# Finer-grained output projection and store at the end of the last layer

A Trainium2 kernel in raw Bass, reviewed for correctness before it was run.

## The reference

~~~python
import math
import jax, jax.numpy as jnp
from jax import lax
import numpy as np
D_MODEL = 1024
BATCH = 1
SEQ = 512
DEPTH = 2
N_MIXERS = 3
N_HEADS = 8
HEAD_DIM = 128
WIDTH = N_HEADS * HEAD_DIM
ROPE_THETA = 10000.0
NORM_EPS = 1e-6
Q_BLOCK = 128
MOBA_BLOCK = 256
MOBA_TOPK = 3
MOBA_Q_CHUNK = 8
DIFF_SUB_DIM = HEAD_DIM // 2
DIFF_LAMBDA_STD = 0.1
kernel_name = "hybrid_moba_fox_diffattn_gated"
def _layers_of(kind):
    return len(range(kind, DEPTH, N_MIXERS))
def rms_norm(x, g):
    x32 = x.astype(jnp.float32)
    y = x32 * lax.rsqrt(jnp.mean(x32 * x32, axis=-1, keepdims=True) + NORM_EPS)
    return (y * g.astype(jnp.float32)).astype(x.dtype)
def rope_tables(seq, dim):
    inv = 1.0 / (ROPE_THETA ** (jnp.arange(0, dim, 2, dtype=jnp.float32) / dim))
    ang = jnp.arange(seq, dtype=jnp.float32)[:, None] * inv[None, :]
    return jnp.cos(ang), jnp.sin(ang)
def apply_rope(x, cos, sin):
    x32 = x.astype(jnp.float32)
    x1, x2 = jnp.split(x32, 2, axis=-1)
    out = jnp.concatenate([x1 * cos - x2 * sin, x2 * cos + x1 * sin], axis=-1)
    return out.astype(x.dtype)
def split_heads(t, n):
    b, s, _ = t.shape
    return t.reshape(b, s, n, -1).transpose(0, 2, 1, 3)
def merge_heads(t):
    b, h, s, d = t.shape
    return t.transpose(0, 2, 1, 3).reshape(b, s, h * d)
def gather_blocks(blocks, idx):
    return jax.vmap(jax.vmap(lambda bl, ix: bl[ix]))(blocks, idx)
def moba_attention(q, k, v):
    b, h, s, d = q.shape
    nb = -(-s // MOBA_BLOCK)
    pad = nb * MOBA_BLOCK - s
    kb = jnp.pad(k, ((0, 0), (0, 0), (0, pad), (0, 0))).reshape(b, h, nb, MOBA_BLOCK, d)
    vb = jnp.pad(v, ((0, 0), (0, 0), (0, pad), (0, 0))).reshape(b, h, nb, MOBA_BLOCK, d)
    topk = min(MOBA_TOPK, nb - 1)
    scale = d ** -0.5
    if topk > 0:
        k_mean = jnp.mean(kb.astype(jnp.float32), axis=3)
        gate = jnp.einsum('bhsd,bhnd->bhsn', q, k_mean.astype(q.dtype),
                          preferred_element_type=jnp.float32)
        q_blk = jnp.arange(s) // MOBA_BLOCK
        past = jnp.arange(nb)[None, :] < q_blk[:, None]
        gate = jnp.where(past, gate, -jnp.inf)
        _, sel = lax.top_k(gate, topk)
    def chunk(c):
        t0 = c * MOBA_Q_CHUNK
        qc = lax.dynamic_slice_in_dim(q, t0, MOBA_Q_CHUNK, axis=2)
        tq = t0 + jnp.arange(MOBA_Q_CHUNK)
        own = t0 // MOBA_BLOCK
        k_own = lax.dynamic_index_in_dim(kb, own, axis=2, keepdims=False)
        v_own = lax.dynamic_index_in_dim(vb, own, axis=2, keepdims=False)
        s_own = jnp.einsum('bhqd,bhkd->bhqk', qc, k_own,
                           preferred_element_type=jnp.float32) * scale
        kpos = own * MOBA_BLOCK + jnp.arange(MOBA_BLOCK)
        s_own = jnp.where(kpos[None, :] <= tq[:, None], s_own, -jnp.inf)
        if topk == 0:
            p_own = jax.nn.softmax(s_own, axis=-1)
            return jnp.einsum('bhqk,bhkd->bhqd', p_own.astype(v.dtype), v_own)
        sel_c = lax.dynamic_slice_in_dim(sel, t0, MOBA_Q_CHUNK, axis=2)
        k_sel = gather_blocks(kb, sel_c)
        v_sel = gather_blocks(vb, sel_c)
        s_sel = jnp.einsum('bhqd,bhqnkd->bhqnk', qc, k_sel,
                           preferred_element_type=jnp.float32) * scale
        valid = sel_c < own
        s_sel = jnp.where(valid[..., None], s_sel, -jnp.inf)
        s_sel = s_sel.reshape(b, h, MOBA_Q_CHUNK, topk * MOBA_BLOCK)
        p = jax.nn.softmax(jnp.concatenate([s_sel, s_own], axis=-1), axis=-1).astype(v.dtype)
        p_sel = p[..., :topk * MOBA_BLOCK].reshape(b, h, MOBA_Q_CHUNK, topk, MOBA_BLOCK)
        p_own = p[..., topk * MOBA_BLOCK:]
        return (jnp.einsum('bhqnk,bhqnkd->bhqd', p_sel, v_sel)
                + jnp.einsum('bhqk,bhkd->bhqd', p_own, v_own))
    outs = lax.map(chunk, jnp.arange(s // MOBA_Q_CHUNK))
    return outs.transpose(1, 2, 0, 3, 4).reshape(b, h, s, d)
def forgetting_attention(q, k, v, log_f):
    b, h, s, d = q.shape
    scale = d ** -0.5
    c = jnp.cumsum(log_f, axis=-1)
    kpos = jnp.arange(s)
    def block(i):
        t0 = i * Q_BLOCK
        qb = lax.dynamic_slice_in_dim(q, t0, Q_BLOCK, axis=2)
        cq = lax.dynamic_slice_in_dim(c, t0, Q_BLOCK, axis=2)
        tq = t0 + jnp.arange(Q_BLOCK)
        sc = (jnp.einsum('bhqd,bhkd->bhqk', qb, k, preferred_element_type=jnp.float32) * scale
              + (cq[..., :, None] - c[..., None, :]))
        sc = jnp.where(kpos[None, :] <= tq[:, None], sc, -jnp.inf)
        p = jax.nn.softmax(sc, axis=-1)
        return jnp.einsum('bhqk,bhkd->bhqd', p.astype(v.dtype), v)
    outs = lax.map(block, jnp.arange(s // Q_BLOCK))
    return outs.transpose(1, 2, 0, 3, 4).reshape(b, h, s, d)
def differential_attention(q1, q2, k1, k2, v, lam):
    b, h, s, d = q1.shape
    scale = d ** -0.5
    kpos = jnp.arange(s)
    def block(i):
        t0 = i * Q_BLOCK
        tq = t0 + jnp.arange(Q_BLOCK)
        mask = kpos[None, :] <= tq[:, None]
        qb1 = lax.dynamic_slice_in_dim(q1, t0, Q_BLOCK, axis=2)
        qb2 = lax.dynamic_slice_in_dim(q2, t0, Q_BLOCK, axis=2)
        s1 = jnp.einsum('bhqd,bhkd->bhqk', qb1, k1, preferred_element_type=jnp.float32) * scale
        s2 = jnp.einsum('bhqd,bhkd->bhqk', qb2, k2, preferred_element_type=jnp.float32) * scale
        p = (jax.nn.softmax(jnp.where(mask, s1, -jnp.inf), axis=-1)
             - lam * jax.nn.softmax(jnp.where(mask, s2, -jnp.inf), axis=-1))
        return jnp.einsum('bhqk,bhkd->bhqd', p.astype(v.dtype), v)
    outs = lax.map(block, jnp.arange(s // Q_BLOCK))
    return outs.transpose(1, 2, 0, 3, 4).reshape(b, h, s, v.shape[-1])
def setup_inputs(seed: int = 0) -> dict:
    key = jax.random.key(seed)
    ks = jax.random.split(key, 20)
    na, nbl, nc = _layers_of(0), _layers_of(1), _layers_of(2)
    f32 = jnp.float32
    w_in_scale = D_MODEL ** -0.5
    w_out_scale = WIDTH ** -0.5
    def gain(k, shape):
        return 1.0 + 0.02 * jax.random.normal(k, shape, f32)
    return {
        "x": jax.random.normal(ks[0], (BATCH, SEQ, D_MODEL), f32),
        "norm_g": gain(ks[1], (DEPTH, D_MODEL)),
        "w_out": jax.random.normal(ks[2], (DEPTH, WIDTH, D_MODEL), f32) * w_out_scale,
        "a_w_in": jax.random.normal(ks[3], (na, D_MODEL, 4 * WIDTH), f32) * w_in_scale,
        "a_q_norm": gain(ks[4], (na, HEAD_DIM)),
        "a_k_norm": gain(ks[5], (na, HEAD_DIM)),
        "b_w_in": jax.random.normal(ks[6], (nbl, D_MODEL, 4 * WIDTH + N_HEADS), f32) * w_in_scale,
        "b_f_bias": jax.random.uniform(ks[7], (nbl, N_HEADS), f32, minval=1.0, maxval=4.0),
        "b_q_norm": gain(ks[8], (nbl, HEAD_DIM)),
        "b_k_norm": gain(ks[9], (nbl, HEAD_DIM)),
        "c_w_in": jax.random.normal(ks[10], (nc, D_MODEL, 4 * WIDTH), f32) * w_in_scale,
        "c_q_norm": gain(ks[11], (nc, DIFF_SUB_DIM)),
        "c_k_norm": gain(ks[12], (nc, DIFF_SUB_DIM)),
        "c_lambda_q1": DIFF_LAMBDA_STD * jax.random.normal(ks[13], (nc, DIFF_SUB_DIM), f32),
        "c_lambda_k1": DIFF_LAMBDA_STD * jax.random.normal(ks[14], (nc, DIFF_SUB_DIM), f32),
        "c_lambda_q2": DIFF_LAMBDA_STD * jax.random.normal(ks[15], (nc, DIFF_SUB_DIM), f32),
        "c_lambda_k2": DIFF_LAMBDA_STD * jax.random.normal(ks[16], (nc, DIFF_SUB_DIM), f32),
        "c_subln": gain(ks[17], (nc, HEAD_DIM)),
    }
def reference(x, norm_g, w_out, a_w_in, a_q_norm, a_k_norm, b_w_in, b_f_bias, b_q_norm, b_k_norm,
              c_w_in, c_q_norm, c_k_norm, c_lambda_q1, c_lambda_k1, c_lambda_q2, c_lambda_k2, c_subln):
    b, s, _ = x.shape
    cos_h, sin_h = rope_tables(s, HEAD_DIM)
    cos_d, sin_d = rope_tables(s, DIFF_SUB_DIM)
    for i in range(DEPTH):
        kind = i % N_MIXERS
        j = i // N_MIXERS
        hdn = rms_norm(x, norm_g[i])
        if kind == 0:
            proj = hdn @ a_w_in[j]
            q, k, v, z = jnp.split(proj, 4, axis=-1)
            q = apply_rope(rms_norm(split_heads(q, N_HEADS), a_q_norm[j]), cos_h, sin_h)
            k = apply_rope(rms_norm(split_heads(k, N_HEADS), a_k_norm[j]), cos_h, sin_h)
            y = moba_attention(q, k, split_heads(v, N_HEADS))
        elif kind == 1:
            proj = hdn @ b_w_in[j]
            q, k, v, z = jnp.split(proj[..., :4 * WIDTH], 4, axis=-1)
            f_logit = (proj[..., 4 * WIDTH:] + b_f_bias[j]).astype(jnp.float32)
            log_f = jax.nn.log_sigmoid(f_logit).transpose(0, 2, 1)
            q = rms_norm(split_heads(q, N_HEADS), b_q_norm[j])
            k = rms_norm(split_heads(k, N_HEADS), b_k_norm[j])
            y = forgetting_attention(q, k, split_heads(v, N_HEADS), log_f)
        else:
            proj = hdn @ c_w_in[j]
            q, k, v, z = jnp.split(proj, 4, axis=-1)
            q = q.reshape(b, s, N_HEADS, 2, DIFF_SUB_DIM).transpose(0, 2, 3, 1, 4)
            k = k.reshape(b, s, N_HEADS, 2, DIFF_SUB_DIM).transpose(0, 2, 3, 1, 4)
            q = apply_rope(rms_norm(q, c_q_norm[j]), cos_d, sin_d)
            k = apply_rope(rms_norm(k, c_k_norm[j]), cos_d, sin_d)
            lambda_init = 0.8 - 0.6 * math.exp(-0.3 * i)
            lam = (jnp.exp(jnp.sum(c_lambda_q1[j] * c_lambda_k1[j]).astype(jnp.float32))
                   - jnp.exp(jnp.sum(c_lambda_q2[j] * c_lambda_k2[j]).astype(jnp.float32))
                   + lambda_init)
            y = differential_attention(q[:, :, 0], q[:, :, 1], k[:, :, 0], k[:, :, 1],
                                       split_heads(v, N_HEADS), lam)
            y = rms_norm(y, c_subln[j]) * (1.0 - lambda_init)
        y = merge_heads(y) * jax.nn.silu(z)
        x = x + y @ w_out[i]
    return x
_drawn_inputs = setup_inputs
def setup_inputs(seed=0):
    import zlib
    import numpy as np
    out = dict(_drawn_inputs(seed))
    spreads = {}
    factors = {'norm_g': 5.593, 'a_q_norm': 8.0, 'a_k_norm': 8.0, 'b_q_norm': 8.0, 'b_k_norm': 8.0}
    for name, (base, spread) in spreads.items():
        noise = np.random.default_rng([zlib.crc32(name.encode()), seed]).standard_normal(out[name].shape)
        drawn = base * np.exp(spread * noise) if base else spread * noise
        out[name] = __import__('jax').numpy.asarray(drawn.astype(out[name].dtype))
    for name, factor in factors.items():
        out[name] = (out[name] * factor).astype(out[name].dtype)
    return out
~~~

## The kernel before

This version passed the check below.

Parts that the change does not touch are left out, as marked.

~~~python
from contextlib import ExitStack
import concourse.bass as bass
import concourse.mybir as mybir
P = 128
SEQ = 512
DM = 1024
HEADS = 8
LAYERS = 2
TILES = SEQ // P
KC = DM // P
CH = SEQ // TILES * 4
OUT_CHUNKS = DM // CH
JOBS = HEADS + OUT_CHUNKS
WARM_UPS = 24
RAW = 4
EPS = 1e-6
SCALE = float(P) ** -0.5
MASKED = -3.0e38
TRI = sum(P * (t + 1) for t in range(TILES))
F32 = mybir.dt.float32
F32R = mybir.dt.float32r
BF16 = mybir.dt.bfloat16
ALU = mybir.AluOpType
ACT = mybir.ActivationFunctionType
AX = mybir.AxisListType
S_AT = {3: (3, 0), 2: (4, 0), 1: (5, 0), 0: (5, 256)}
T_ORDER = (3, 2, 1, 0)
PT_AT = {0: (3, 0), 1: (4, 0), 2: (5, 0), 3: (5, 256)}
P_COL = {t: sum(P * (u + 1) for u in range(t)) for t in range(TILES)}
PT_COL = {j: sum(SEQ - P * i for i in range(j)) for j in range(TILES)}
PT_GROUPS = ((0,), (1,), (2, 3))
def build_trunk(nc, x, norm_g, w_out, a_w_in, a_q_norm, a_k_norm, b_w_in, b_f_bias, b_q_norm,
                b_k_norm, rope_cos, rope_sin, out):
    with ExitStack() as ctx:
        def sb(name, shape, dt=F32):
            return ctx.enter_context(nc.sbuf_tensor(name, shape, dt))
        def sem(name):
            return ctx.enter_context(nc.semaphore(name))
# ... lines 39 to 44 left out
        with nc.sbuf_tensor("first_raw", [P, KC, CH], F32) as first_raw, \
             nc.sbuf_tensor("wf_raw", [P, KC, HEADS], F32) as wf_raw, \
             nc.sbuf_tensor("gains", [P, 2, P], F32) as gains, \
             nc.sbuf_tensor("xn_2", [P, DM], F32) as xn_2:
            pass
        yT_hi = sb("yT_hi", [P, HEADS, SEQ], F32R)
        yT_lo = sb("yT_lo", [P, HEADS, SEQ], F32R)
        qkn = sb("qkn", [P, TILES, 2, P])
        rot = sb("rot", [P, 2, 2, P])
# ... lines 54 to 83 left out
        banks = ctx.enter_context(nc.psum_tensor("banks", [P, 8, SEQ], F32))
        Z_BANK, QT_BANK, Y_BANK = 2, 6, 7
        LOGF_BANK, CUM_BANK = 3, 4
        x_in = [sem(f"x_in{t}") for t in range(TILES)]
        small_in = sem("small_in")
        tables_in = sem("tables_in")
        gain_in = [sem(f"gain_in{n}") for n in range(LAYERS)]
        qk_gain_in = sem("qk_gain_in")
        first_in = [sem(f"first_in{k}") for k in range(KC)]
        raw_in = [sem(f"raw_in{n}") for n in range(RAW)]
        out_saved = sem("out_saved")
        const_steps = sem("const_steps")
        consts_set = sem("consts_set")
# ... lines 97 to 132 left out
        z_done = sem("z_done")
        ez_set = sem("ez_set")
        ez1_set = sem("ez1_set")
        gate_set = sem("gate_set")
        o_done = sem("o_done")
        x_added = sem("x_added")
        f_done = sem("f_done")
        f_step = sem("f_step")
        f_act = sem("f_act")
        cum_done = sem("cum_done")
        wf_split = sem("wf_split")
        chi_set = sem("chi_set")
        c_set = sem("c_set")
        pick_set = sem("pick_set")
        block = ctx.enter_context(nc.Block())
        def wait(eng, s, n):
            if not isinstance(n, int) or n > 0:
                eng.wait_ge(s, n)
        def f32(ap):
            return ap.bitcast(F32)
        def bcast(ap, n):
            return ap.unsqueeze(1).broadcast_to([ap.shape[0], n, ap.shape[1]])
        def unit_bank(c, t):
            return QT_BANK if c == 0 and t == 3 else t
        def normed(layer, t):
            if layer == 0 and t == 2:
                return xn_2[:, :]
            if t == 0 or (layer == 1 and t % 2 == 0):
                return qkn[:, :, :, :].rearrange("p a b n -> p (a b n)")
            return probs[:, 0:DM]
        def heads_loop(eng, layer, first, period, last):
            first(layer)
            period(layer, 0, 0)
            with eng.Fori(0, HEADS // 2 - 1) as i:
                for s in range(2):
                    period(layer, 2 * i + 1 + s, 1 - s)
            last(layer)
        @block.sync
        def _(sp):
            w_in = (a_w_in, b_w_in)
            def load_job(layer, h, src_of):
                j = JOBS * layer + h
                for k in range(KC):
                    if not isinstance(j, int) or j > 1 or k >= RAW:
                        sp.wait_ge(wlo_set, KC * j + k - RAW + 1)
                    load_chunk(w_raw[:, k % RAW, :], src_of(k), raw_in[k % RAW])
            def load_chunk(dst, src, loaded):
                if len(src.shape) == 3:
                    dst = dst.rearrange("p (g n) -> p g n", n=P)
                sp.dma_start(dst, src).then_inc(loaded, 16)
            def load_first(ks):
                for k in ks:
                    load_chunk(first_raw[:, k, :], head_src(0, 0)(k), first_in[k])
            def head_src(layer, h):
                def src(k):
                    rows = w_in[layer][0, k * P:(k + 1) * P, 0:4 * DM].rearrange("p (g n) -> p g n", g=4)
                    return rows[:, :, bass.ds(h * P, P)]
                return src
            def out_src(layer, c):
                return lambda k: w_out[layer, k * P:(k + 1) * P, c * CH:(c + 1) * CH]
            def load_x(t):
                sp.dma_start(xs[:, t, :], x[0, t * P:(t + 1) * P, :]).then_inc(x_in[t], 16)
            def load_tables():
                for m in range(2):
                    sp.dma_start(gains[:, m, :], (a_q_norm, a_k_norm)[m][0].partition_broadcast(P)).then_inc(tables_in, 16)
                sp.dma_start(cos_t[:, :, 1, :], rope_cos.rearrange("(t p) n -> p t n", p=P)).then_inc(tables_in, 16)
                sp.dma_start(sin_t[:, :, 1, :], rope_sin.rearrange("(t p) n -> p t n", p=P)).then_inc(tables_in, 16)
            def load_forget():
                sp.dma_start(wf_raw[:, :, :], b_w_in[0, :, 4 * DM:].rearrange("(k p) n -> p k n", p=P)).then_inc(small_in, 16)
                sp.dma_start(fbias[:, :], b_f_bias[0].partition_broadcast(P)).then_inc(small_in, 16)
            load_x(0)
            sp.dma_start(gz[:, :, :].rearrange("p a n -> p (a n)"),
                         norm_g[0].partition_broadcast(P)).then_inc(gain_in[0], 16)
            load_first(range(0, 4))
            load_x(1)
            load_first(range(4, KC))
            load_x(2)
            load_tables()
            load_x(3)
            load_forget()
            load_job(0, 1, head_src(0, 1))
            for layer in range(LAYERS):
                with sp.Fori(0 if layer else 2, HEADS) as h:
                    load_job(layer, h, head_src(layer, h))
                for c in range(OUT_CHUNKS):
                    load_job(layer, HEADS + c, out_src(layer, c))
                if layer + 1 < LAYERS:
                    sp.wait_ge(ylo_set, HEADS * (layer + 1))
                    sp.dma_start(gz[:, :, :].rearrange("p a n -> p (a n)"),
                                 norm_g[layer + 1].partition_broadcast(P)).then_inc(gain_in[layer + 1], 16)
                    sp.dma_start(cos_t[:, 0, 0, :], b_q_norm[0].partition_broadcast(P)).then_inc(qk_gain_in, 16)
                    sp.dma_start(cos_t[:, 0, 1, :], b_k_norm[0].partition_broadcast(P)).then_inc(qk_gain_in, 16)
            for t in range(TILES):
                sp.wait_ge(x_added, TILES * OUT_CHUNKS * (LAYERS - 1) + TILES * (OUT_CHUNKS - 1) + t + 1)
                sp.dma_start(out[0, t * P:(t + 1) * P, :], xs[:, t, :]).then_inc(out_saved, 16)
            sp.wait_ge(out_saved, 16 * TILES)
        @block.tensor
        def _(pe):
            def three(dst, pairs, first, last):
                n = len(pairs)
                for m, ((ah, al), (bh, bl)) in enumerate(pairs):
                    pe.matmul(dst, ah, bh, start=first and m == 0, stop=False)
                    pe.matmul(dst, ah, bl, start=False, stop=False)
                    mm = pe.matmul(dst, al, bh, start=False, stop=last and m == n - 1)
                return mm
            def warm_up():
                for _ in range(WARM_UPS):
                    pe.transpose(banks[:, Y_BANK, 0:P], ident[:, :], ident[:, :])
            def turn_hidden(layer, t):
                n = TILES * layer + t
                buf = normed(layer, t)
                for half in range(2):
                    pe.wait_ge(xn_set, 2 * n + half + 1)
                    wait(pe, hTlo_set, 2 * (n - 1) + half + 1)
                    for k in range(4):
                        c = half * 4 + k
                        mm = pe.transpose(banks[:, QT_BANK + half, k * P:(k + 1) * P],
                                          buf[:, c * P:(c + 1) * P], ident[:, :])
                    mm.then_inc(hT_turned, 1)
            def qkv(layer, h, slot, t, halfway=None):
                a = TILES * (HEADS * layer + h) + t
                first_tile = isinstance(a, int) and a == 0
                if t == 0 and not first_tile:
                    wait(pe, wlo_set, KC * (JOBS * layer + h + 1))
                wait(pe, vlo_set, a - 1)
                for k in range(KC):
                    if k == KC // 2 and halfway:
                        halfway()
                    if isinstance(h, int) and h == 0 and k % 4 == 0:
                        pe.wait_ge(hTlo_set, 2 * (TILES * layer + t) + k // 4 + 1)
                    if first_tile:
                        pe.wait_ge(wlo_odd if k % 2 else wlo_set, k // 2 + 1 if k % 2 else k + 2)
                    mm = three(banks[:, t % 2, 0:3 * P],
                               [((hT_hi[:, k, t * P:(t + 1) * P], hT_lo[:, k, t * P:(t + 1) * P]),
                                 (w_hi[:, slot, k, 0:3 * P], w_lo[:, slot, k, 0:3 * P]))], k == 0, k == KC - 1)
                mm.then_inc(a_done, 1)
            def zproj(layer, h, slot):
                g = HEADS * layer + h
                wait(pe, gate_set, g)
                mm = three(banks[:, Z_BANK, :],
                           [((w_hi[:, slot, k, 3 * P:], w_lo[:, slot, k, 3 * P:]),
                             (hT_hi[:, k, :], hT_lo[:, k, :])) for k in range(KC)], True, True)
                mm.then_inc(z_done, 1)
            def turn_qk(layer, h):
                g = HEADS * layer + h
# ... lines 278 to 280 left out
                for m in range(2):
                    for t in range(TILES):
                        mm = pe.transpose(banks[:, QT_BANK + m, t * P:(t + 1) * P], qkn[:, t, m, :], ident[:, :])
                    mm.then_inc(qk_turned, 1)
            def scores(layer, h, s):
                g = HEADS * layer + h
# ... lines 287 to 291 left out
                for t in T_ORDER:
                    bank, col = S_AT[t]
                    w = P * (t + 1)
                    dst = banks[:, bank, col:col + w]
                    rows = slice(t * P, (t + 1) * P)
                    qh, ql = qkT_hi[:, 0, rows], qkT_lo[:, 0, rows]
                    kh, kl = qkT_hi[:, 1, 0:w], qkT_lo[:, 1, 0:w]
                    pe.matmul(dst, qh, kh, start=True, stop=False)
                    pe.matmul(dst, qh, kl, start=False, stop=False)
                    if layer == 1:
                        pe.matmul(dst, pick[:, s, :], crows[:, 0:w], start=False, stop=False)
                    mm = pe.matmul(dst, ql, kh, start=False, stop=True)
                    if t != 1:
                        mm.then_inc(s_done, 1)
            def turn_probs(layer, h):
                g = HEADS * layer + h
                pe.wait_ge(probs_set, TILES * (g + 1))
                for js in PT_GROUPS:
                    for j in js:
                        bank, col = PT_AT[j]
                        for t in range(j, TILES):
                            mm = pe.transpose(banks[:, bank, col + (t - j) * P:col + (t - j + 1) * P],
                                              probs[:, P_COL[t] + j * P:P_COL[t] + (j + 1) * P], ident[:, :])
                    mm.then_inc(p_turned, 1)
            def values(layer, h, s):
                g = HEADS * layer + h
                pe.wait_ge(pTlo_set, 3 * (g + 1))
                pe.wait_ge(vlo_set, TILES * (g + 1))
                wait(pe, qkTlo_set, 2 * (g + 1))
                parts = ((v_hi, pT_hi), (v_hi, pT_lo), (v_lo, pT_hi))
                work = [(0, *parts[0]), *((j, *ab) for j in range(1, TILES) for ab in parts),
                        (0, *parts[1]), (0, *parts[2])]
                for n, (j, a, b) in enumerate(work):
                    w = SEQ - j * P
                    mm = pe.matmul(banks[:, Y_BANK, j * P:SEQ], a[:, s, j, :], b[:, PT_COL[j]:PT_COL[j] + w],
                                   start=n == 0, stop=n == len(work) - 1)
                mm.then_inc(y_done, 1)
            def project(layer, c, t, ks, first, last):
                mm = three(banks[:, unit_bank(c, t), :],
                           [((yT_hi[:, k, t * P:(t + 1) * P], yT_lo[:, k, t * P:(t + 1) * P]),
                             (w_hi[:, c, k, :], w_lo[:, c, k, :])) for k in ks], first, last)
                if last:
                    mm.then_inc(o_done, 1)
            def logf():
                pe.wait_ge(wf_split, 2)
                for t in range(TILES):
                    mm = three(banks[:, LOGF_BANK, t * HEADS:(t + 1) * HEADS],
                               [((hT_hi[:, k, t * P:(t + 1) * P], hT_lo[:, k, t * P:(t + 1) * P]),
                                 (wf_hi[:, k, :], wf_lo[:, k, :])) for k in range(KC)], True, True)
                mm.then_inc(f_done, 1)
            def cumulate():
                pe.wait_ge(f_step, 4)
                pe.wait_ge(tri_set, 2)
                for t in range(TILES):
                    mm = pe.matmul(banks[0:HEADS, CUM_BANK, t * P:SEQ], flog[:, 3, t, :],
                                   sin_t[:, :, :, :].rearrange("p a b n -> p (a b n)")[:, 0:SEQ - t * P],
                                   start=t == 0, stop=t == TILES - 1)
                mm.then_inc(cum_done, 1)
            def first(layer):
                if layer == 0:
                    pe.wait_ge(consts_set, 1)
                    warm_up()
                    turn_hidden(layer, 0)
                    for t in range(TILES):
                        qkv(layer, 0, 0, t, (lambda: turn_hidden(layer, t + 1)) if t + 1 < TILES else None)
                else:
                    qkv(layer, 0, 0, 0)
                    turn_hidden(layer, TILES - 1)
# ... lines 360 to 376 left out
                turn_qk(layer, h + 1)
            def last(layer):
                g = HEADS * (layer + 1)
                u = TILES * OUT_CHUNKS * layer
                h = HEADS - 1
                pe.wait_ge(wlo_set, KC * (JOBS * layer + HEADS + 1))
                pe.wait_ge(ylo_set, g - 1)
                pe.wait_ge(vlo_set, TILES * g)
                project(layer, 0, 0, range(7), True, False)
                scores(layer, h, 1)
                project(layer, 0, 1, range(7), True, False)
                project(layer, 0, 3, range(5), True, False)
                turn_probs(layer, h)
                project(layer, 0, 3, range(5, 7), False, False)
                pe.wait_ge(gate_set, g)
                project(layer, 0, 2, range(3), True, False)
                values(layer, h, 1)
                project(layer, 0, 2, range(3, 7), False, False)
                pe.wait_ge(ylo_set, g)
                for t in range(TILES):
                    project(layer, 0, t, [h], False, True)
                pe.wait_ge(wlo_set, KC * (JOBS * layer + HEADS + 2))
                for t in range(TILES):
                    pe.wait_ge(x_added, u + 1 + t)
                    project(layer, 1, t, range(HEADS), True, True)
                    if layer + 1 < LAYERS and t >= 1:
                        turn_hidden(layer + 1, t - 1)
            for layer in range(LAYERS):
                heads_loop(pe, layer, first, period, last)
        @block.scalar
        def _(act):
            def split_w(layer, h, slot, ks):
                j = JOBS * layer + h
                for k in ks:
                    if k == 0:
                        if isinstance(h, int) and h < 2:
                            wait(act, o_done, TILES * (OUT_CHUNKS * (layer - 1) + h + 1))
                        else:
                            wait(act, z_done, HEADS * layer + h - 1)
                    raw = w_raw[:, k % RAW, :]
                    if isinstance(j, int) and j == 0:
                        raw = first_raw[:, k, :]
                        act.wait_ge(first_in[k], 16)
                    else:
                        act.wait_ge(raw_in[k % RAW], 16 * (2 * (j - 1) + k // RAW + 1))
                    act.activation(w_hi[:, slot, k, :], raw, ACT.Copy).then_inc(whi_set, 1)
            def square_x(layer, t):
                n = TILES * layer + t
                if layer == 0:
                    act.wait_ge(x_in[t], 16)
                else:
                    act.wait_ge(x_added, TILES * OUT_CHUNKS * layer - TILES + t + 1)
                act.activation(hT_hi[:, :, t * P:(t + 1) * P], xs[:, t, :].rearrange("p (k n) -> p k n", k=KC),
                               ACT.Square, scale=DM ** -0.5, accum_out=ssx[:, t, 0:1]).then_inc(xsq_set, 1)
            def split_hidden(layer, t):
                n = TILES * layer + t
                for half in range(2):
                    act.wait_ge(hT_turned, 2 * n + half + 1)
                    act.activation(hT_hi[:, 4 * half:4 * half + 4, t * P:(t + 1) * P],
                                   banks[:, QT_BANK + half, :].rearrange("p (k n) -> p k n", k=4),
                                   ACT.Copy).then_inc(hThi_set, 1)
            def read_qkv(layer, h, s, t):
# ... lines 439 to 447 left out
            def split_qk(layer, h):
                g = HEADS * layer + h
                for m in range(2):
                    act.wait_ge(qk_turned, 2 * g + m + 1)
                    act.activation(qkT_hi[:, m, :], banks[:, QT_BANK + m, :], ACT.Copy).then_inc(qkThi_set, 1)
            def exps(layer, h):
                g = HEADS * layer + h
                wait(act, p_turned, 3 * g)
                for n, t in enumerate(T_ORDER):
                    bank, col = S_AT[t]
                    w = P * (t + 1)
                    act.wait_ge(max_set, TILES * g + (n + 1 if n < 2 else TILES))
                    act.activation(probs[:, P_COL[t]:P_COL[t] + w], banks[:, bank, col:col + w], ACT.Exp,
                                   bias=negmax[:, t:t + 1], accum_out=rowsum[:, t:t + 1]).then_inc(exp_set, 1)
            def split_probs(layer, h):
                g = HEADS * layer + h
                for n, js in enumerate(PT_GROUPS):
                    w = sum(SEQ - j * P for j in js)
                    c = PT_COL[js[0]]
                    act.wait_ge(p_turned, 3 * g + n + 1)
                    act.activation(pT_hi[:, c:c + w], banks[:, PT_AT[js[0]][0], 0:w], ACT.Copy).then_inc(pThi_set, 1)
            def split_y(layer, h):
                g = HEADS * layer + h
                act.wait_ge(y_gated, g + 1)
                act.activation(yT_hi[:, bass.ds(h, 1), :].rearrange("p a n -> p (a n)"), gz[:, 1, :],
                               ACT.Copy).then_inc(yhi_set, 1)
            def exp_z(layer, h):
# ... lines 475 to 478 left out
            def first(layer):
                if layer == 0:
# ... lines 481 to 488 left out
                    for t in range(TILES):
# ... lines 490 to 494 left out
                        if t + 1 < TILES:
                            split_w(layer, 1, 1, (2 * t, 2 * t + 1))
                        else:
                            act.wait_ge(small_in, 32)
                            act.activation(wf_hi[:, :, :], wf_raw[:, :, :], ACT.Copy).then_inc(wf_split, 1)
                else:
                    read_qkv(layer, 0, 0, 0)
                    split_hidden(layer, TILES - 1)
# ... lines 503 to 547 left out
        def _(dve):
            def norm_x(layer, t):
# ... lines 550 to 552 left out
                dve.wait_ge(gain_in[layer], 16)
                wait(dve, hT_turned, 2 * (n - 1) if layer or t == 3 else 0)
                for half in range(2):
                    cols = slice(half * DM // 2, (half + 1) * DM // 2)
# ... lines 557 to 582 left out
            def rot_steps(layer, h, t):
                return 3 * (TILES * h + t) if layer == 0 else 3 * TILES * HEADS + TILES * h + t
            def read_qkv(layer, h, s, t):
                a = TILES * (HEADS * layer + h) + t
# ... lines 587 to 590 left out
                if layer == 0:
                    dve.tensor_tensor(rot[:, 0], qk, cos_t[:, t], ALU.mult).then_inc(rot_set, 1)
                    swapped = banks[:, t % 2, 0:2 * P].rearrange("p (m a n) -> p m a n", m=2, a=2)[:, :, ::-1, :]
                    dve.tensor_tensor(rot[:, 1].rearrange("p m (a n) -> p m a n", a=2), swapped,
                                      sin_t[:, t].rearrange("p m (a n) -> p m a n", a=2), ALU.mult).then_inc(rot_set, 1)
                else:
                    dve.tensor_tensor(rot[:, 0], qk, cos_t[:, 0], ALU.mult).then_inc(rot_set, 1)
                dve.tensor_tensor(v_lo[:, s, t, :], banks[:, t % 2, 2 * P:3 * P], f32(v_hi[:, s, t, :]),
                                  ALU.subtract).then_inc(vlo_set, 1)
                if layer == 0:
                    dve.wait_ge(rot_set, r + 2)
                    dve.tensor_tensor(rot[:, 0], rot[:, 0], rot[:, 1], ALU.add).then_inc(rot_set, 1)
            def norm_qk(layer, h, t):
                a = TILES * (HEADS * layer + h) + t
                dve.wait_ge(rot_set, rot_steps(layer, h, t) + (3 if layer == 0 else 1))
                dve.wait_ge(rstd_set, a + 1)
                for m in range(2):
                    last = dve.tensor_scalar(qkn[:, t, m, :], rot[:, 0, m, :], rstd[:, t % 2, m:m + 1], None, ALU.mult)
                last.then_inc(qkn_set, 1)
            def split_qk(layer, h):
                g = HEADS * layer + h
                for m in range(2):
                    dve.wait_ge(qkThi_set, 2 * g + m + 1)
                    dve.tensor_tensor(qkT_lo[:, m, :], banks[:, QT_BANK + m, :], f32(qkT_hi[:, m, :]),
                                      ALU.subtract).then_inc(qkTlo_set, 1)
            def maxima(layer, h):
                g = HEADS * layer + h
                def mask_tile(n):
                    t = T_ORDER[n]
                    bank, col = S_AT[t]
                    block_at = banks[:, bank, col + P * t:col + P * (t + 1)]
                    dve.wait_ge(s_done, 3 * g + min(n, 2) + 1)
                    dve.tensor_tensor(block_at, block_at, mask[:, :], ALU.add).then_inc(mask_added, 1)
                wait(dve, exp_set, TILES * g)
                mask_tile(0)
                for n, t in enumerate(T_ORDER):
                    bank, col = S_AT[t]
                    if n + 1 < TILES:
                        mask_tile(n + 1)
                    dve.wait_ge(mask_added, TILES * g + n + 1)
                    dve.tensor_reduce(negmax[:, t:t + 1], banks[:, bank, col:col + P * (t + 1)], AX.X, ALU.max,
                                      negate=True).then_inc(max_set, 1)
            def normalise(layer, h):
                g = HEADS * layer + h
                for n, t in enumerate(T_ORDER):
                    dve.wait_ge(exp_set, TILES * g + n + 1)
                    dve.reciprocal(rinv[:, t:t + 1], rowsum[:, t:t + 1]).then_inc(rinv_set, 1)
                for n, t in enumerate(T_ORDER):
                    p = probs[:, P_COL[t]:P_COL[t] + P * (t + 1)]
                    dve.wait_ge(rinv_set, TILES * g + n + 1)
                    dve.tensor_scalar(p, p, rinv[:, t:t + 1], None, ALU.mult).then_inc(probs_set, 1)
            def split_probs(layer, h):
                g = HEADS * layer + h
                for n, js in enumerate(PT_GROUPS):
                    w = sum(SEQ - j * P for j in js)
                    c = PT_COL[js[0]]
# ... lines 647 to 649 left out
            def gate_y(layer, h):
# ... lines 651 to 655 left out
                row = bass.ds(h, 1)
                dve.tensor_tensor(yT_lo[:, row, :].rearrange("p a n -> p (a n)"), gz[:, 1, :],
                                  f32(yT_hi[:, row, :].rearrange("p a n -> p (a n)")),
                                  ALU.subtract).then_inc(ylo_set, 1)
            def silu(layer, h):
                g = HEADS * layer + h
                dve.wait_ge(ez_set, g + 1)
                dve.tensor_scalar(gz[:, 0, :], gz[:, 0, :], 1.0, None, ALU.add).then_inc(ez1_set, 1)
            def silu_part(layer, h, n):
                g = HEADS * layer + h
                part = gz[:, 0, n * P:(n + 1) * P]
                if n == 0:
                    dve.wait_ge(ez1_set, 5 * g + 1)
                dve.reciprocal(part, part).then_inc(ez1_set, 1)
                if n == 3:
                    dve.wait_ge(ez1_set, 5 * g + 5)
                    wait(dve, ylo_set, g)
                    dve.tensor_tensor(gz[:, 1, :], banks[:, Z_BANK, :], gz[:, 0, :], ALU.mult).then_inc(gate_set, 1)
            def set_pick(h, s):
                wait(dve, s_done, 3 * (HEADS + h - 1))
                dve.tensor_scalar(pick[:, s, :], ident[:, :], 0.0, onehot[:, bass.ds(h, 1)],
                                  ALU.mult, ALU.add).then_inc(pick_set, 1)
            def add_unit(layer, u):
                c, t = divmod(u, TILES)
                n = TILES * OUT_CHUNKS * layer + u
                dve.wait_ge(o_done, n + 1)
                part = xs[:, t, c * CH:(c + 1) * CH]
                dve.tensor_tensor(part, banks[:, unit_bank(c, t), :], part, ALU.add).then_inc(x_added, 1)
            def log_sigmoid():
                f, e, ln, lf = (flog[:, n] for n in range(4))
                dve.wait_ge(f_done, 1)
                dve.tensor_tensor(f, banks[:, LOGF_BANK, 0:TILES * HEADS].rearrange("p (t h) -> p t h", t=TILES),
                                  bcast(fbias[:, :], TILES), ALU.add).then_inc(f_step, 1)
                dve.wait_ge(f_step, 1)
                dve.scalar_tensor_tensor(out=e, in0=f, scalar=-1.0, in1=f, op0=ALU.mult,
                                         op1=ALU.max).then_inc(f_step, 1)
                dve.wait_ge(f_act, 1)
                dve.tensor_scalar(e, e, 1.0, None, ALU.add).then_inc(f_step, 1)
                dve.wait_ge(f_act, 2)
                dve.scalar_tensor_tensor(out=lf, in0=f, scalar=0.0, in1=ln, op0=ALU.min,
                                         op1=ALU.subtract).then_inc(f_step, 1)
            def first(layer):
                if layer == 0:
                    norm_x(layer, 0)
                    split_w_odd((1,))
                    split_hidden(layer, 0)
                    split_w_odd((3,))
                    norm_x(layer, 1)
                    split_w_odd((5, 7))
                    split_hidden(layer, 1)
                    norm_x(layer, 2)
                    rope_tables()
                    split_hidden(layer, 2)
# ... lines 709 to 719 left out
                    dve.tensor_tensor(wf_lo[:, :, :], wf_raw[:, :, :], f32(wf_hi[:, :, :]),
                                      ALU.subtract).then_inc(wf_split, 1)
                else:
                    dve.wait_ge(qk_gain_in, 32)
                    dve.tensor_scalar(cos_t[:, 0, 0, :], cos_t[:, 0, 0, :], SCALE, None, ALU.mult).then_inc(tables_set, 1)
# ... lines 725 to 747 left out
                read_qkv(layer, h + 1, 1 - s, 1)
                silu_part(layer, h, 1)
                norm_qk(layer, h + 1, 1)
                silu_part(layer, h, 2)
                split_probs(layer, h)
                silu_part(layer, h, 3)
                read_qkv(layer, h + 1, 1 - s, 2)
                norm_qk(layer, h + 1, 2)
                read_qkv(layer, h + 1, 1 - s, 3)
                gate_y(layer, h)
                norm_qk(layer, h + 1, 3)
                if layer == 1:
                    set_pick(h + 1, 1 - s)
                split_qk(layer, h + 1)
            def last(layer):
                h = HEADS - 1
                silu(layer, h)
                maxima(layer, h)
                silu_part(layer, h, 0)
                normalise(layer, h)
                for n in range(1, 4):
                    silu_part(layer, h, n)
                split_probs(layer, h)
                gate_y(layer, h)
                for u in range(TILES * OUT_CHUNKS):
                    add_unit(layer, u)
                    t = u - TILES
                    if layer + 1 < LAYERS and t >= 0:
                        norm_x(layer + 1, t)
                        if t >= 1:
                            split_hidden(layer + 1, t - 1)
            for layer in range(LAYERS):
                heads_loop(dve, layer, first, period, last)
        @block.gpsimd
        def _(pool):
            def split_w(layer, h, slot, ks, by=1):
                j = JOBS * layer + h
                for k in ks:
                    wait(pool, whi_set, KC * j + k + 1)
                    raw = first_raw[:, k, :] if isinstance(j, int) and j == 0 else w_raw[:, k % RAW, :]
                    pool.tensor_tensor(w_lo[:, slot, k, :], raw, f32(w_hi[:, slot, k, :]),
                                       ALU.subtract).then_inc(wlo_set, by)
            def rstd_x(layer, t):
                n = TILES * layer + t
                pool.wait_ge(xsq_set, n + 1)
                pool.tensor_tensor(msx[:, t:t + 1], ssx[:, t, 0:1], eps[:, 0:1], ALU.add).then_inc(xms_set, 1)
                pool.wait_ge(xms_set, n + 1)
                pool.tensor_tensor(ssx[:, t, 1:2], msx[:, t:t + 1], power[:, 0:1],
                                   ALU.pow).then_inc(xrs_set, 1)
            def rstd_qk(layer, h, t):
                a = TILES * (HEADS * layer + h) + t
                pool.wait_ge(ssq_set, a + 1)
                wait(pool, qkn_set, a - 1)
                pool.tensor_tensor(msq[:, t % 2, :], ssq[:, t % 2, :], eps[:, :], ALU.add).then_inc(msq_set, 1)
                pool.wait_ge(msq_set, a + 1)
                pool.tensor_tensor(rstd[:, t % 2, :], msq[:, t % 2, :], power[:, :], ALU.pow).then_inc(rstd_set, 1)
# ... lines 804 to 820 left out
            def first(layer):
                if layer == 0:
# ... lines 823 to 832 left out
                    rstd_x(layer, 3)
                else:
                    tri = sin_t[:, :, :, :].rearrange("p a b n -> p (a b n)")[:, 0:SEQ]
                    pool.wait_ge(qkn_set, TILES * HEADS)
# ... lines 837 to 853 left out
            def last(layer):
                split_w(layer, HEADS + 1, 1, range(KC))
                if layer + 1 < LAYERS:
                    for t in range(TILES):
                        split_w(layer + 1, 0, 0, (2 * t, 2 * t + 1))
                        rstd_x(layer + 1, t)
            for layer in range(LAYERS):
                heads_loop(pool, layer, first, period, last)
_INS = ["x", "norm_g", "w_out", "a_w_in", "a_q_norm", "a_k_norm", "b_w_in", "b_f_bias", "b_q_norm", "b_k_norm"]
_OUT = ((1, SEQ, DM), "float32")
def rope_constants():
# ... lines 865 to 869 left out
    assert cos.shape == (SEQ, half)
    return np.concatenate([cos, cos], 1), np.concatenate([-sin, sin], 1)
def kernel(**inputs):
    import numpy as np
# ... lines 874 to 879 left out
    for name, a in given.items():
        arrays[f"in_{name}_dram"] = a
        args.append(nc.dram_tensor(f"in_{name}_dram", a.shape, mybir.dt.from_np(a.dtype), kind="ExternalInput").ap())
    shape, dtype = _OUT
    args.append(nc.dram_tensor("out_0_dram", shape, mybir.dt.from_np(np.dtype(dtype)), kind="ExternalOutput").ap())
    build_trunk(nc, *args)
    r = run_bass_kernel_spmd(nc, [arrays], core_ids=[0])
    return r.results[0]["out_0_dram"]
~~~

## The change

The tail of the kernel is shortened by storing each piece of the result as soon as its residual add is done, instead of storing whole 1024-column rows once both column chunks are finished. A shared list, `out_parts`, names the PSUM bank, row tile and columns of every piece. Its last unit is cut into two 256-column halves in two banks, so the add and store of the first half overlap the matmuls of the second. The vector and sync engines walk this list in the last layer, and the tensor engine takes its last two parts from it; layer 0 keeps its old path.

~~~diff
--- before.py
+++ after.py
@@ -153,8 +153,12 @@
         def bcast(ap, n):
             return ap.unsqueeze(1).broadcast_to([ap.shape[0], n, ap.shape[1]])
         def unit_bank(c, t):
             return QT_BANK if c == 0 and t == 3 else t
+        out_parts = [(unit_bank(c, t), t, slice(c * CH, (c + 1) * CH)) for c in range(OUT_CHUNKS) for t in range(TILES)]
+        bank, t, cols = out_parts.pop()
+        out_parts += [(bank, t, slice(cols.start, cols.start + CH // 2)),
+                      (QT_BANK, t, slice(cols.start + CH // 2, cols.stop))]
         def normed(layer, t):
             if layer == 0 and t == 2:
                 return xn_2[:, :]
             if t == 0 or (layer == 1 and t % 2 == 0):
@@ -221,12 +225,12 @@
                     sp.dma_start(gz[:, :, :].rearrange("p a n -> p (a n)"),
                                  norm_g[layer + 1].partition_broadcast(P)).then_inc(gain_in[layer + 1], 16)
                     sp.dma_start(cos_t[:, 0, 0, :], b_q_norm[0].partition_broadcast(P)).then_inc(qk_gain_in, 16)
                     sp.dma_start(cos_t[:, 0, 1, :], b_k_norm[0].partition_broadcast(P)).then_inc(qk_gain_in, 16)
-            for t in range(TILES):
-                sp.wait_ge(x_added, TILES * OUT_CHUNKS * (LAYERS - 1) + TILES * (OUT_CHUNKS - 1) + t + 1)
-                sp.dma_start(out[0, t * P:(t + 1) * P, :], xs[:, t, :]).then_inc(out_saved, 16)
-            sp.wait_ge(out_saved, 16 * TILES)
+            for n, (_, t, cols) in enumerate(out_parts):
+                sp.wait_ge(x_added, TILES * OUT_CHUNKS * (LAYERS - 1) + n + 1)
+                sp.dma_start(out[0, t * P:(t + 1) * P, cols], xs[:, t, cols]).then_inc(out_saved, 16)
+            sp.wait_ge(out_saved, 16 * len(out_parts))
         @block.tensor
         def _(pe):
             def three(dst, pairs, first, last):
                 n = len(pairs)
@@ -331,8 +335,14 @@
                            [((yT_hi[:, k, t * P:(t + 1) * P], yT_lo[:, k, t * P:(t + 1) * P]),
                              (w_hi[:, c, k, :], w_lo[:, c, k, :])) for k in ks], first, last)
                 if last:
                     mm.then_inc(o_done, 1)
+            def project_part(bank, t, cols):
+                w = slice(cols.start - CH, cols.stop - CH)
+                mm = three(banks[:, bank, 0:w.stop - w.start],
+                           [((yT_hi[:, k, t * P:(t + 1) * P], yT_lo[:, k, t * P:(t + 1) * P]),
+                             (w_hi[:, 1, k, w], w_lo[:, 1, k, w])) for k in range(HEADS)], True, True)
+                mm.then_inc(o_done, 1)
             def logf():
                 pe.wait_ge(wf_split, 2)
                 for t in range(TILES):
                     mm = three(banks[:, LOGF_BANK, t * HEADS:(t + 1) * HEADS],
@@ -397,9 +407,13 @@
                     project(layer, 0, t, [h], False, True)
                 pe.wait_ge(wlo_set, KC * (JOBS * layer + HEADS + 2))
                 for t in range(TILES):
                     pe.wait_ge(x_added, u + 1 + t)
-                    project(layer, 1, t, range(HEADS), True, True)
+                    if layer + 1 == LAYERS and t == TILES - 1:
+                        for part in out_parts[-2:]:
+                            project_part(*part)
+                    else:
+                        project(layer, 1, t, range(HEADS), True, True)
                     if layer + 1 < LAYERS and t >= 1:
                         turn_hidden(layer + 1, t - 1)
             for layer in range(LAYERS):
                 heads_loop(pe, layer, first, period, last)
@@ -680,8 +694,12 @@
                 n = TILES * OUT_CHUNKS * layer + u
                 dve.wait_ge(o_done, n + 1)
                 part = xs[:, t, c * CH:(c + 1) * CH]
                 dve.tensor_tensor(part, banks[:, unit_bank(c, t), :], part, ALU.add).then_inc(x_added, 1)
+            def add_part(n, bank, t, cols):
+                dve.wait_ge(o_done, TILES * OUT_CHUNKS * (LAYERS - 1) + n + 1)
+                dve.tensor_tensor(xs[:, t, cols], banks[:, bank, 0:cols.stop - cols.start], xs[:, t, cols],
+                                  ALU.add).then_inc(x_added, 1)
             def log_sigmoid():
                 f, e, ln, lf = (flog[:, n] for n in range(4))
                 dve.wait_ge(f_done, 1)
                 dve.tensor_tensor(f, banks[:, LOGF_BANK, 0:TILES * HEADS].rearrange("p (t h) -> p t h", t=TILES),
@@ -768,12 +786,16 @@
                 for n in range(1, 4):
                     silu_part(layer, h, n)
                 split_probs(layer, h)
                 gate_y(layer, h)
+                if layer + 1 == LAYERS:
+                    for n, part in enumerate(out_parts):
+                        add_part(n, *part)
+                    return
                 for u in range(TILES * OUT_CHUNKS):
                     add_unit(layer, u)
                     t = u - TILES
-                    if layer + 1 < LAYERS and t >= 0:
+                    if t >= 0:
                         norm_x(layer + 1, t)
                         if t >= 1:
                             split_hidden(layer + 1, t - 1)
             for layer in range(LAYERS):
~~~

## The check

The check is the build for the chip, then a run in the instruction-level simulator with its race detector on. The run must end, and the outputs must be finite and agree with the reference within bounds. The ways it can end:

A. it passes
B. a data race: two accesses to the same memory (SBUF, PSUM or DRAM) that nothing orders, a PSUM bank conflict among them
C. a semaphore race: a wait that different increments can meet, or an increment or clear that is not ordered with a wait and can change what the wait sees
D. deadlock or hang: instructions wait on each other for ever, whether the build finds the cycle, the simulator stops, or the run times out
E. NaN or inf turns up in an output or on the way
F. wrong values: finite, but they differ from the reference by more than the check allows
G. a read of memory that was never written or still holds another tile's data, or an access out of bounds
H. the build refuses the kernel: no space, an operand or instruction that the hardware rules do not allow, or a check of the builder such as low-precision accumulation
I. the chip stops the program with an error

## The review, before the run

**The list.** With `CH` = 512, `OUT_CHUNKS` = 2 and `TILES` = 4, the comprehension gives eight entries. The popped one is bank 3, tile 3, columns 512:1024. It is replaced by (3, 3, 512:768) and (6, 3, 768:1024), which makes nine parts. The first seven match the old units in order, bank and columns, including bank 6 for c=0, t=3. The new function-level names `bank`, `t` and `cols` are shadowed by locals or parameters wherever the nested functions shown use them.

**o_done.** Layer 0 leaves 8. In layer 1 the closing `project(layer, 0, t, [h], False, True)` calls bring it to 12. Three c=1 projects bring it to 15, and the two `project_part` calls to 16 and 17. `add_part` waits for `8 + n + 1` with n = 0..8, so 9..17, in the order PE produces them. PE is the only incrementer.

**x_added.** DVE adds 8 in layer 0 and 9 in layer 1. SP waits for 9..17 in list order. PE's waits `u + 1 + t` are 9..12, all met by c=0 adds, which still come first. There is no cycle: the c=0 adds need only o_done 9..12, which PE signals before these waits.

**out_saved.** There are nine DMAs of 16 each and one wait for `16 * len(out_parts)` = 144. Only the full total is awaited, so sharing the semaphore is harmless.

**Bank 6, the place that deserves the least trust.** The second half reuses the bank that held c=0, t=3. Its reader is `add_part` for n = 3, which takes x_added to 12. Before either half, PE executes `pe.wait_ge(x_added, u + 1 + t)` with u = 8 and t = 3, which is 12. The read has therefore finished before the overwrite. The earlier Q/K readers of bank 6 were already ordered before the c=0 project.

**Bank 3.** The old code wrote this bank at the same point. `values` waits for `pTlo_set` before this, so the probability reads are over. While PE fills bank 6, DVE reads bank 3, and these are different banks. While PE fills bank 3, DVE can at most be reading banks 0..2.

**Accumulation.** Each half calls `three(..., True, True)`, so its first matmul has `start=True` and its last has `stop=True`. The PSUM page of the Trainium skill says that a start clears written-bits over the whole bank. The halves are in different banks and no open group shares either one. DVE reads exactly the 256 columns written.

**Shapes and operands.** `w = slice(cols.start - CH, cols.stop - CH)` gives 0:256 and 256:512, applied to slot 1, which `project(layer, 1, ...)` also used. `wlo_set` is awaited just before the loop. Destination and moving operand are both 256 wide; existing matmuls of this kind already use other widths, such as 384 and 512. The sum over k has the same order per element, so the numerics do not move.

**xs.** A store of `xs[:, t, cols]` can run while DVE adds into other columns of the same row. The byte ranges are disjoint, and each store waits for the add of its own columns. No later write touches stored columns. Layer 1's `norm_x` and squares finished reading xs long before.

**DRAM.** Stores to one row tile now interleave: columns 0:512 and 512:1024 of the same 128 rows, unordered with each other. They share no element. A race check by bounding interval would object, but the kernel already relies on strided precision in SBUF: `hT_hi` slices for tile t are read while those for t+1 are written.

**DVE `last`.** The early `return` fires only for the final layer, after `gate_y`. Dropping `layer + 1 < LAYERS` from the condition is safe because only layer 0 reaches that loop. Layer 0 still calls `add_unit` eight times, so ACT's squares see the counts they expect.

**Uninitialised reads.** None were found: every PSUM column read and every xs column stored has been written.

Chances: A 93%, B 3%, C 1%, D 1%, E 0.3%, F 0.7%, G 0.3%, H 0.5%, I 0.2%.

Forecast: A.

## The result

The version passed the check.

## Which parts matter

Each of these was run through the same check:

- the change without its part at lines 225 to 228 (from `for t in range(TILES):`) of the kernel before: failed with a data race ("RaceCondition: Single-core race (core 0) / WRITE(xs) without proper synchronization with prior op READ(xs) that updates out_saved to 64, but this WRITE only waited on out_saved >= 0. The prior op is SDMA packets on HWDGE queue of SP (qSPDynamicHW) engines 0,1,2,3,4,5,6,7,8,9,10,11,12,13,14,15 (#177 on engine 0). / Prior Instruction I-302 :  SP DMACopy wait:S[x_added]>=16 out=[dt.float32@out_0_dram_set+393216:[[1024, 128], [1, 1024]]] in=[dt.float32@xs_set+3072:[[4096, 128], [1, 1024]]] queue=qSPDynamicHW mode=Copy oob_is_err=True cce_op=AluOpType.bypass ")

## Why

The version passed, so no pair of accesses in the new tail was reported unordered. One variant was run, and it shows that the new SP loop is needed.

**Store waits.** The new list has nine parts, so in the last layer DVE raises `x_added` from 8 to 17. The new SP loop waits `TILES * OUT_CHUNKS * (LAYERS - 1) + n + 1`, which is 9 to 17, and stores `xs[:, t, cols]`. Each store therefore waits for the add of its own columns.

With the old SP loop kept, the waits are 13, 14, 15 and 16, and each store takes a whole 1024-column row. The first three still match: parts n = 4, 5 and 6 are the second chunk of tiles 0, 1 and 2.

The fourth does not. Count 16 is now reached by part n = 7, which covers tile 3, columns 512:768. The add to columns 768:1024 is the seventeenth, and the store is already allowed to read them.

The report fits this, though it does not name the writing instruction. The DMA waits `S[x_added]>=16`, reads 1024 columns from `xs_set+3072` (tile 3) and raises `out_saved` to 64. The WRITE(xs) conflicts with it and had waited only on `out_saved >= 0`. The old wait still had a reachable value; it had stopped meaning that the row was finished.

**Stores overlapping adds.** In the passing version a store of one column range may overlap a DVE add to another range of the same row. Two stores also write different columns of the same output rows with no order between them. The element sets are disjoint, and the pass shows that the detector did not object.

**Bank 6.** The second half goes to `QT_BANK`, which earlier held c=0, t=3. DVE's read of that unit is part n = 3 and takes `x_added` to 12. PE runs `pe.wait_ge(x_added, u + 1 + t)` with u = 8 and t = 3, again 12, before either half. Without that wait the half could overwrite a sum not yet added (not run).

**Two banks for two halves.** DVE may read the first half in bank 3 as soon as `o_done` reaches 16, while PE still computes the second half. Had both halves shared bank 3, that read could have met PE writes in the same bank; the PSUM page of the Trainium skill calls this a collision even at disjoint columns (not run). Each half also opens its own accumulation group, so in separate banks neither start clears the other's written-bits.

**Producer and consumer counts.** PE signals `o_done` up to 17 and DVE waits for 9 to 17 in the same order. The order agrees: DVE follows `out_parts`, PE's old loops produce the first seven units in that list's order, and PE takes the last two from `out_parts[-2:]`. PE's waits on `x_added` stop at 12, and the add that reaches 12 waits for `o_done` 12, signalled earlier in PE's code, so these waits form no cycle.

**Numbers.** `w` selects 0:256 and 256:512 of weight slot 1. The k loop and the order of the three products are unchanged for each element.

The evidence does not isolate the PE or DVE parts: neither was left out alone. It also does not show whether the change saves time.

## On a chip

No run on a chip is shown, so speed and the real overlap of the shorter stores stay open. The PSUM page of the Trainium skill says the chip raises an error on a same bank and quadrant collision instead of stalling; by the code the two halves use banks 3 and 6, and bank 6 is reused only after `x_added` reaches 12, so no collision is expected there.

## The review in hindsight

The forecast was right. The deciding step was counting nine parts and matching waits 9 to 17 against DVE's nine adds on both `o_done` and `x_added`; the variant with the old SP loop failed exactly because wait 16 no longer meant the last add. The bank 6 argument, value 12 before either half, also holds by the code.

One weakness is real. The review closed the DRAM doubt about interleaved column stores by analogy with SBUF slices, which does not prove how DRAM ranges are compared; the pass, not that argument, settled it.

## What to carry to other kernels

When one unit of work is split, recount every wait on the semaphore that its completion raises, in every engine. An old threshold can still be reached and yet name an earlier piece: here 16 meant the whole row before the split and only three quarters of it after. Narrow the consumer's access to the piece its count proves done. When the pieces are meant to overlap, put them in different PSUM banks and check who last read or wrote each bank and what orders that access before the new write.
